# A change to a kernel

A Trainium2 kernel in Tile. Each change is traced through the code before it is run; then its result is given, and at the end why.

## The inputs

From the reference program:

~~~python
D_MODEL = 2048
BATCH = 1
SEQ = 256
DEPTH = 1
HEAD_DIM = 128
ATTN_WIDTH = D_MODEL // 2
N_ATTN_HEADS = ATTN_WIDTH // HEAD_DIM
CONV_WIDTH = D_MODEL - ATTN_WIDTH
CONV_K = 3
IN_WIDTH = 3 * ATTN_WIDTH + 3 * CONV_WIDTH
D_FF = ((8 * D_MODEL // 3 + 255) // 256) * 256
N_MOD = 9
Q_BLOCK = 128
FFN_RES = 0.5
EPS = 1e-6
kernel_name = "hymba_stickbreak_shortconv_macaron_adaln"
_drawn_inputs = setup_inputs
def setup_inputs(seed: int = 0) -> dict:
    key = jax.random.key(seed)
    ks = jax.random.split(key, 13)
    f32 = jnp.float32
    def nrm(k, shape, scale):
        return jax.random.normal(k, shape, f32) * scale
    return {
        "x": nrm(ks[0], (BATCH, SEQ, D_MODEL), 1.0),
        "c": nrm(ks[1], (BATCH, D_MODEL), 1.0),
        "w_ada": nrm(ks[2], (DEPTH, D_MODEL, N_MOD * D_MODEL), 0.5 * D_MODEL ** -0.5),
        "b_ada": nrm(ks[3], (DEPTH, N_MOD * D_MODEL), 0.02),
        "w1_gu": nrm(ks[4], (DEPTH, D_MODEL, 2 * D_FF), D_MODEL ** -0.5),
        "w1_down": nrm(ks[5], (DEPTH, D_FF, D_MODEL), D_FF ** -0.5),
        "w_in": nrm(ks[6], (DEPTH, D_MODEL, IN_WIDTH), D_MODEL ** -0.5),
        "q_norm_w": 1.0 + nrm(ks[7], (DEPTH, HEAD_DIM), 0.02),
        "k_norm_w": 1.0 + nrm(ks[8], (DEPTH, HEAD_DIM), 0.02),
        "conv_w": nrm(ks[9], (DEPTH, CONV_K, CONV_WIDTH), CONV_K ** -0.5),
        "w_out": nrm(ks[10], (DEPTH, D_MODEL, D_MODEL), D_MODEL ** -0.5),
        "w2_gu": nrm(ks[11], (DEPTH, D_MODEL, 2 * D_FF), D_MODEL ** -0.5),
        "w2_down": nrm(ks[12], (DEPTH, D_FF, D_MODEL), D_FF ** -0.5),
    }
def setup_inputs(seed=0):
    import zlib
    import numpy as np
    out = dict(_drawn_inputs(seed))
    spreads = {}
    factors = {'q_norm_w': 28.813, 'k_norm_w': 25.244}
    for name, (base, spread) in spreads.items():
        noise = np.random.default_rng([zlib.crc32(name.encode()), seed]).standard_normal(out[name].shape)
        drawn = base * np.exp(spread * noise) if base else spread * noise
        out[name] = __import__('jax').numpy.asarray(drawn.astype(out[name].dtype))
    for name, factor in factors.items():
        out[name] = (out[name] * factor).astype(out[name].dtype)
    return out
~~~

## The kernel

This version passes the check below. Parts that the changes do not touch are left out, as marked.

~~~python
import math
from collections import deque
from contextlib import ExitStack
import concourse.bass as bass
import concourse.tile as tile
from concourse import mybir
from concourse._compat import with_exitstack
from concourse.masks import make_identity
F32 = mybir.dt.float32
F32R = mybir.dt.float32r
AF = mybir.ActivationFunctionType
ALU = mybir.AluOpType
AX = mybir.AxisListType
P = 128
T = 256
D = 2048
KD = D // P
FF = 5632
H = 8
HD = 128
AW = 1024
EPS = 1e-6
# ... lines 23 to 28 stand in the diff
        self.tc, self.nc = tc, tc.nc
        self.x, self.c, self.out = x[0], c, out[0]
        self.w_ada, self.b_ada = w_ada[0], b_ada
        self.w1_gu, self.w1_down, self.w2_gu, self.w2_down = w1_gu[0], w1_down[0], w2_gu[0], w2_down[0]
        self.w_in, self.w_out = w_in[0], w_out[0]
        self.qn_w, self.kn_w, self.conv_w = q_norm_w, k_norm_w, conv_w[0]
        pool = lambda name, bufs, **kw: ctx.enter_context(tc.tile_pool(name=name, bufs=bufs, **kw))
        self.const = pool("const", 1)
        self.big = pool("big", 6)
# ... lines 38 to 44 stand in the diff
        self.n = 0
        self.later = deque()
    def nm(self, s):
        self.n += 1
        return f"{s}_{self.n}"
    def tmp(self):
        return self.t2.tile([P, 520], F32, tag="t2", name=self.nm("t2"))
    def misc(self):
        return self.psM.tile([P, 512], F32, tag="m", name=self.nm("m"))
    def acc(self):
        return self.psA.tile([P, 2, 512], F32, tag="acc", name=self.nm("acc"))
    def bigt(self, dt=F32R):
        return self.big.tile([P, 4, 2, T], dt, tag="big", name=self.nm("big"))
    def tiny(self, w=8, tag="tiny"):
        return self.small.tile([P, w], F32, tag=f"{tag}{w}", name=self.nm(tag))
    def constants(self):
        nc = self.nc
        self.ident = self.const.tile([P, P], F32, name="ident")
        make_identity(nc, self.ident)
        self.ones = self.const.tile([P, P], F32, name="ones")
        nc.vector.memset(self.ones, 1.0)
        self.epsb = self.const.tile([P, 1], F32, name="epsb")
        nc.vector.memset(self.epsb, EPS)
        self.later_keys = self.const.tile([P, P], F32, name="later_keys")
        nc.gpsimd.memset(self.later_keys, 1.0)
        nc.gpsimd.affine_select(out=self.later_keys, in_=self.later_keys, compare_op=ALU.is_gt, fill=0.0,
                                base=0, pattern=[[-1, P]], channel_multiplier=1)
        self.causal = self.const.tile([P, 384], F32, name="causal")
        nc.gpsimd.memset(self.causal, 0.0)
# ... lines 74 to 94 stand in the diff
        vec = self.const.tile([P, 186], F32, name="vec")
        nc.vector.tensor_copy(vec[:, 0:58], ps[:, 0:58])
        nc.vector.tensor_copy(vec[:, 58:186], ps[:, P:2 * P])
        self.b_lo, self.b_hi = vec[:, 58:186], vec[:, 16:32]
        self.convw = vec[:, 32:56].rearrange("p (k j) -> p k j", j=8)
        self.qw, self.kw = vec[:, 56:57], vec[:, 57:58]
        self.cact = self.const.tile([P, 16], F32, name="cact")
        nc.scalar.activation(self.cact, vec[:, 0:16], AF.Silu)
# ... lines 103 to 150 stand in the diff
        for e in self.later:
            e[0] -= 1
        for e in due:
            e[1]()
# ... lines 155 to 192 stand in the diff
            for kk in range(2):
                for i in range(2):
                    cs = slice((2 * pr + i) * P, (2 * pr + i + 1) * P)
                    o = accs[pr][:, i, :]
                    nc.tensor.matmul(o, hi[:, kk, cs], rhs[kk].rearrange("p a t -> p (a t)"),
                                     start=first and kk == 0, stop=False)
                    nc.tensor.matmul(o[:, 0:T], lo[:, kk, cs], rhs[kk][:, 0, :],
                                     start=False, stop=last and kk == 1)
    def group_T(self, w, rows, c0, rhs_of, finish, before=None):
        state = {}
        out = []
        nu = len(rows)
        def make(u):
            def cons(h, hi, lo):
                first, last = u == 0 and h == 0, u == nu - 1 and h == 1
                if before is not None:
                    before(2 * u + h)
                if first:
                    state["accs"] = [self.acc(), self.acc()]
                self.mm_T(state["accs"], hi, lo, [rhs_of(4 * u + 2 * h + kk) for kk in range(2)], first, last)
                if last:
                    for pr in range(2):
                        finish(pr, state["accs"][pr])
            return cons
        for u in range(nu):
            out.append(self.weights(w, rows[u], c0, make(u)))
        return out
    def half_sum(self, acc, out):
        nc = self.nc
        part = self.tmp()
        p3 = part[:, 0:512].rearrange("p (i t) -> p i t", i=2)
        nc.scalar.copy(p3, acc[:, :, T:2 * T])
        nc.vector.tensor_add(out, acc[:, :, 0:T], p3)
    def split(self, dst, src):
# ... lines 227 to 358 stand in the diff
        def go():
            for tt in range(2):
                ps = self.misc()
                for i in range(2):
                    nc.tensor.transpose(ps[:, i * P:(i + 1) * P], self.xT[:, d0 + i, tt * P:(tt + 1) * P], self.ident)
                o = self.tmp()
                if tt == 0:
                    nc.scalar.copy(o[:, 0:T], ps[:, 0:T])
                else:
# ... lines 368 to 387 stand in the diff
                for tt in range(2):
                    ts = slice(tt * P, (tt + 1) * P)
                    for kk in range(2):
                        hk = self.hS[:, 4 * u + 2 * h + kk]
                        nc.tensor.matmul(acc[:, tt, :], hk[:, 0, ts], hi[:, kk, :], start=first and kk == 0, stop=False)
                        nc.tensor.matmul(acc[:, tt, :], hk[:, 0, ts], lo[:, kk, :], start=False, stop=False)
                        nc.tensor.matmul(acc[:, tt, :], hk[:, 1, ts], hi[:, kk, :], start=False, stop=last and kk == 1)
                if last:
                    finish(acc)
            return cons
        for u in range(4):
            out.append(self.weights(self.w_in, 512 * u, c0, make(u)))
        return out
    def mixer(self):
        nc = self.nc
        self.hooks = deque()
        st = {"mix": {}}
        def heads(dst, gain, hg):
# ... lines 406 to 417 stand in the diff
                    rb = r[:, 4 * tt:4 * tt + 4].rearrange("p (h o) -> p h o", o=1).broadcast_to([P, 4, HD])
                    nc.vector.tensor_mul(t, acc[:, tt, :].rearrange("p (h d) -> p h d", d=HD), rb)
                    qn.append(t)
                def go():
                    for hp in range(2):
                        ps = self.misc()
                        for i in range(2):
                            for tt in range(2):
# ... lines 426 to 432 stand in the diff
                v = st["v"].rearrange("p a t -> p (a t)").rearrange("p (tt c) -> p tt c", tt=2)
# ... lines 434 to 440 stand in the diff
            def fin_c(pr, acc):
                t = self.tmp()
                cst["c", pr] = t[:, 0:512].rearrange("p (i t) -> p i t", i=2)
                self.half_sum(acc, cst["c", pr])
            def fin_u(pr, acc):
                s = self.tmp()
                s3 = s[:, 0:512].rearrange("p (i t) -> p i t", i=2)
                self.half_sum(acc, s3)
                g = self.tmp()[:, 0:516].rearrange("p (i t) -> p i t", i=2)
                nc.vector.memset(g[:, :, 0:2], 0.0)
                nc.vector.tensor_mul(g[:, :, 2:258], s3, cst["c", pr])
                y = self.tmp()[:, 0:512].rearrange("p (i t) -> p i t", i=2)
                for i in range(2):
                    b = 4 * j + 2 * pr + i
                    nc.vector.tensor_scalar_mul(y[:, i, :], g[:, i, 0:T], self.convw[:, 0, b:b + 1])
                    for k in (1, 2):
                        nc.vector.scalar_tensor_tensor(y[:, i, :], g[:, i, k:k + T], self.convw[:, k, b:b + 1], y[:, i, :],
                                                       op0=ALU.mult, op1=ALU.add)
                cst["y", pr] = y
            def fin_b(pr, acc):
                if pr == 0:
                    st["mix"][2 + j] = self.bigt()
                s = self.tmp()
                s3 = s[:, 0:512].rearrange("p (i t) -> p i t", i=2)
                self.half_sum(acc, s3)
                nc.vector.tensor_mul(s3, s3, cst["y", pr])
                self.split(st["mix"][2 + j][:, 2 * pr:2 * pr + 2], s3)
            rows = [512 * u for u in range(4)]
            rhs = lambda k: self.hS[:, k]
            c = 512 * j
# ... lines 471 to 503 stand in the diff
            nc.scalar.activation(e, e, AF.Ln, bias=1.0)
            nc.vector.scalar_tensor_tensor(sp, z, 0.0, e, op0=ALU.max, op1=ALU.add)
            nc.vector.scalar_tensor_tensor(z, z, 0.0, e, op0=ALU.min, op1=ALU.subtract)
            S[h] = (z, sp)
        def tail(h):
            z, sp = S[h]
            ps = self.misc()
            nc.tensor.matmul(ps[:, 0:384], self.later_keys, sp, start=True, stop=False)
            nc.tensor.matmul(ps[:, P:T], self.ones, sp[:, T:384], start=False, stop=True)
            nc.vector.tensor_sub(z, z, ps[:, 0:384])
            nc.scalar.activation(z, z, AF.Exp)
        def values(h):
            a, _ = S[h]
            ps = self.misc()
            v = st["vv"]
            nc.tensor.matmul(ps[:, 0:T], v[:, 0, h * HD:(h + 1) * HD], a[:, 0:T], start=True, stop=False)
            nc.tensor.matmul(ps[:, P:T], v[:, 1, h * HD:(h + 1) * HD], a[:, T:384], start=False, stop=True)
            m = h // 4
            if m not in st["mix"]:
                st["mix"][m] = self.bigt()
# ... lines 524 to 545 stand in the diff
    k = Kern(ctx, tc, *args)
# ... lines 547 to 563 stand in the diff
_OUTS = [((1, T, D), "float32")]
def kernel(**inputs):
    import numpy as _np
    import concourse.bacc as _bacc
    import concourse.tile as _tile
    from concourse import mybir as _mybir
# ... lines 570 to 572 left out
    for name in _INS:
        a = _np.ascontiguousarray(inputs[name])
        arrays[f"in_{name}_dram"] = a
        args.append(nc.dram_tensor(f"in_{name}_dram", a.shape, _mybir.dt.from_np(a.dtype), kind="ExternalInput").ap())
    for i, (shape, dtype) in enumerate(_OUTS):
        dt = _mybir.dt.from_np(_np.dtype(dtype))
        args.append(nc.dram_tensor(f"out_{i}_dram", shape, dt, kind="ExternalOutput").ap())
# ... lines 580 to 584 left out
~~~

## The check

Each version is built for the chip and then run in the instruction-level simulator with its race detector on. The run must end, and the outputs must be finite and agree with the reference within bounds. A version can fail by a data race, a semaphore race, a deadlock, NaN or inf, wrong values, a read of memory that it has not written, or a refusal by the build. The simulator fills memory that was never written with NaN and refuses most reads of bytes that still belong to an earlier tile. Tile gives a tile its slot at its first write; tiles of one tag take their slots in the order in which the code first writes them, while other ready work may be reordered; a deadlock over slots is found when the kernel is built.

## Change 1, to the kernel above

~~~diff
--- before.py
+++ after.py
@@ -23,6 +23,7 @@
 NEG = -1.0e30
 NRAW = 5
 AHEAD = 3
+GROUPS = ((0, 6), (6, 11))
 class Kern:
     def __init__(self, ctx, tc, x, c, w_ada, b_ada, w1_gu, w1_down, w_in, q_norm_w, k_norm_w,
                  conv_w, w_out, w2_gu, w2_down, out):
@@ -38,7 +39,9 @@
         self.rawp = pool("rawp", NRAW)
         self.hip = pool("hip", AHEAD + 1)
         self.lop = pool("lop", AHEAD + 1)
-        self.t2 = pool("t2", 8)
+        self.adap = pool("adap", 2)
+        self.att = pool("att", 3)
+        self.t2 = pool("t2", 7)
         self.small = pool("small", 4)
         self.psA = pool("psA", 3, space=bass.MemoryType.PSUM)
         self.psM = pool("psM", 2, space=bass.MemoryType.PSUM)
@@ -74,21 +77,22 @@
         for o in (0, 256):
             nc.gpsimd.affine_select(out=self.causal[:, o:o + P], in_=self.causal[:, o:o + P], compare_op=ALU.is_gt,
                                     fill=NEG, base=0, pattern=[[1, P]], channel_multiplier=-1)
-        self.quad = self.const.tile([P, 224], F32, name="quad")
-        nc.vector.memset(self.quad, 0.0)
-        nc.vector.tensor_add(self.quad[:, 96:128], self.ident[:, 0:32], self.ident[:, 32:64])
+        self.quad = self.const.tile([P, P], F32, name="quad")
+        nc.vector.tensor_add(self.quad[:, 0:32], self.ident[:, 0:32], self.ident[:, 32:64])
         for q in (2, 3):
-            nc.vector.tensor_add(self.quad[:, 96:128], self.quad[:, 96:128], self.ident[:, 32 * q:32 * q + 32])
+            nc.vector.tensor_add(self.quad[:, 0:32], self.quad[:, 0:32], self.ident[:, 32 * q:32 * q + 32])
+        for q in (1, 2, 3):
+            nc.vector.tensor_copy(self.quad[:, 32 * q:32 * q + 32], self.quad[:, 0:32])
     def vectors(self):
         nc = self.nc
         rows = self.t2.tile([P, 520], F32, tag="t2", name="rows")
         b = self.b_ada.rearrange("o (j p) -> (o j) p", p=P)
-        nc.sync.dma_start(rows[0:16, P:2 * P], self.c.rearrange("o (j p) -> (o j) p", p=P))
-        nc.sync.dma_start(rows[:, 0:P], b[0:P])
-        nc.sync.dma_start(rows[16:32, P:2 * P], b[P:144])
-        nc.sync.dma_start(rows[32:56, P:2 * P], self.conv_w.rearrange("k (j p) -> (k j) p", p=P))
-        nc.sync.dma_start(rows[56:57, P:2 * P], self.qn_w)
-        nc.sync.dma_start(rows[57:58, P:2 * P], self.kn_w)
+        nc.scalar.dma_start(rows[0:16, P:2 * P], self.c.rearrange("o (j p) -> (o j) p", p=P))
+        nc.scalar.dma_start(rows[:, 0:P], b[0:P])
+        nc.scalar.dma_start(rows[16:32, P:2 * P], b[P:144])
+        nc.scalar.dma_start(rows[32:56, P:2 * P], self.conv_w.rearrange("k (j p) -> (k j) p", p=P))
+        nc.scalar.dma_start(rows[56:57, P:2 * P], self.qn_w)
+        nc.scalar.dma_start(rows[57:58, P:2 * P], self.kn_w)
         ps = self.misc()
         nc.tensor.transpose(ps[:, 0:58], rows[0:58, P:2 * P], self.ident[0:58, 0:58])
         nc.tensor.transpose(ps[:, P:2 * P], rows[:, 0:P], self.ident)
@@ -103,48 +107,81 @@
         self.kws = self.const.tile([P, 1], F32, name="kws")
         nc.vector.tensor_scalar_mul(self.kws, self.kw, 1.0 / math.sqrt(HD))
         self.mod = self.const.tile([P, 144], F32, name="mod")
-    def ada_entries(self, sec, post):
+    def ada_chunk(self, sec, ch, state, done=None):
         out = []
-        state = {}
-        def make(k):
+        def make(r):
             def fn(raw):
                 nc = self.nc
-                raw = raw.rearrange("p a b -> p (a b)")
-                if k == 0:
-                    state["acc"] = self.const.tile([P, D], F32, tag="ada", name=self.nm("ada"))
-                    nc.vector.tensor_scalar_mul(state["acc"], raw, self.cact[:, 0:1])
-                else:
-                    nc.vector.scalar_tensor_tensor(state["acc"], raw, self.cact[:, k:k + 1], state["acc"],
-                                                   op0=ALU.mult, op1=ALU.add)
-                if k == KD - 1:
-                    self.ada_sum(sec, state["acc"], post)
+                if r == 0:
+                    state[sec, ch] = self.adap.tile([P, 512], F32, tag="ada", name=self.nm("ada"))
+                acc = state[sec, ch]
+                for a in range(4):
+                    k = 4 * r + a
+                    if k == 0:
+                        nc.vector.tensor_scalar_mul(acc, raw[:, a, :], self.cact[:, 0:1])
+                    else:
+                        nc.vector.scalar_tensor_tensor(acc, raw[:, a, :], self.cact[:, k:k + 1], acc,
+                                                       op0=ALU.mult, op1=ALU.add)
+                if r == 3 and done is not None:
+                    done(ch, acc)
             return fn
-        for k in range(KD):
-            out.append(dict(kind="ada", fn=make(k),
-                            ap=self.w_ada[k * P:(k + 1) * P, sec * D:(sec + 1) * D].rearrange("p (a b) -> p a b", a=4)))
+        c0 = sec * D + 512 * ch
+        for r in range(4):
+            out.append(dict(kind="ada", fn=make(r),
+                            ap=self.w_ada[512 * r:512 * (r + 1), c0:c0 + 512].rearrange("(k p) c -> p k c", p=P)))
         return out
-    def ada_sum(self, sec, acc, post):
-        nc = self.nc
-        val = self.small.tile([P, 64], F32, tag="val", name=self.nm("val"))
-        for q in range(4):
+    def ada_entries(self, sec, post):
+        st = {}
+        def done(ch, acc):
+            nc = self.nc
+            if ch == 0:
+                st["val"] = self.small.tile([P, 64], F32, tag="val", name=self.nm("val"))
             tr = self.tmp()
-            nc.vector.transpose(tr[:, 0:512], acc[:, 512 * q:512 * (q + 1)])
-            nc.vector.reduce_sum(val[:, 16 * q:16 * (q + 1)], tr[:, 0:512].rearrange("p (b e) -> p b e", e=32), axis=AX.X)
+            nc.vector.transpose(tr[:, 0:512], acc)
+            nc.vector.reduce_sum(st["val"][:, 16 * ch:16 * (ch + 1)], tr[:, 0:512].rearrange("p (b e) -> p b e", e=32), axis=AX.X)
+            if ch == 3:
+                self.at(3, pe)
+                self.at(4, finish)
         def pe():
-            ps = self.misc()
-            v = val.rearrange("p (j q) -> p q j", q=4)
+            st["ps"] = self.misc()
+            self.nc.tensor.matmul(st["ps"][:, 0:64], self.quad, st["val"], start=True, stop=True)
+        def finish():
+            ps = st["ps"][:, 0:64].rearrange("p (j q) -> p q j", q=4)
+            o, b = self.mod[:, 16 * sec:16 * (sec + 1)], self.bias_of(sec)
             for q in range(4):
-                nc.tensor.matmul(ps[:, 0:16], self.quad[:, 96 - 32 * q:224 - 32 * q], v[:, q, :], start=(q == 0), stop=(q == 3))
-            o = self.mod[:, 16 * sec:16 * (sec + 1)]
-            b = self.b_lo[:, 16 * sec:16 * (sec + 1)] if sec < 8 else self.b_hi
-            nc.vector.tensor_add(o, ps[:, 0:16], b)
-            if post == "scale":
-                nc.vector.tensor_scalar_add(o, o, 1.0)
-            elif post == "half":
-                nc.vector.tensor_scalar_mul(o, o, 0.5)
-        self.later.append([2, pe])
+                r = slice(32 * q, 32 * q + 32)
+                self.nc.vector.tensor_add(o[r], ps[r, q, :], b[r])
+            self.ada_post(o, post)
+        return [e for ch in range(4) for e in self.ada_chunk(sec, ch, {}, done)]
+    def ada_post(self, o, post):
+        nc = self.nc
+        if post == "scale":
+            nc.vector.tensor_scalar_add(o, o, 1.0)
+        elif post == "half":
+            nc.vector.tensor_scalar_mul(o, o, 0.5)
+    def bias_of(self, sec):
+        return self.b_lo[:, 16 * sec:16 * (sec + 1)] if sec < 8 else self.b_hi
+    def ada_chunk_sum(self, sec, ch, acc):
+        nc = self.nc
+        ps = self.misc()
+        for j in range(4):
+            nc.tensor.matmul(ps[:, j:j + 1], acc[:, j * P:(j + 1) * P], self.ones[:, 0:1], start=True, stop=True)
+        def post():
+            cs = slice(16 * sec + 4 * ch, 16 * sec + 4 * ch + 4)
+            nc.vector.tensor_add(self.mod[:, cs], ps[:, 0:4], self.b_lo[:, cs])
+            self.ada_post(self.mod[:, cs], "scale" if sec % 3 == 1 else "")
+        return post
     def weights(self, w, r0, c0, cons):
         return dict(kind="w", ap=w[r0:r0 + 512, c0:c0 + 512].rearrange("(k p) c -> p k c", p=P), cons=cons)
+    def at(self, delay, fn):
+        self.later.append([delay, fn])
+    def flush(self):
+        while self.later:
+            first = min(e[0] for e in self.later)
+            due = [e for e in self.later if e[0] == first]
+            self.later = deque(e for e in self.later if e[0] > first)
+            for e in due:
+                e[1]()
     def tick(self):
         due = [e for e in self.later if e[0] <= 0]
         self.later = deque(e for e in self.later if e[0] > 0)
@@ -155,38 +192,45 @@
     def run(self, entries):
         nc = self.nc
         pend = deque()
-        raws = {}
-        issued = 0
-        started = False
+        raws = deque()
+        loads = [e for e in entries if e["kind"] != "call"]
+        issued = done = 0
+        def issue():
+            nonlocal issued
+            while issued < min(len(loads), done + NRAW):
+                raw = self.rawp.tile([P, 4, 512], F32, tag="raw", name=self.nm("raw"))
+                nc.sync.dma_start(raw, loads[issued]["ap"])
+                raws.append(raw)
+                issued += 1
         def consume():
-            nonlocal started
             cons, h, hi, lo = pend.popleft()
-            if not started:
-                while self.later:
-                    self.later.popleft()[1]()
-                started = True
             cons(h, hi, lo)
             self.tick()
-        for cur, e in enumerate(entries):
-            while issued < min(len(entries), cur + NRAW):
-                raw = self.rawp.tile([P, 4, 512], F32, tag="raw", name=self.nm("raw"))
-                nc.sync.dma_start(raw, entries[issued]["ap"])
-                raws[issued] = raw
-                issued += 1
-            raw = raws.pop(cur)
+        for e in entries:
+            if e["kind"] == "call":
+                if e.get("flush"):
+                    while pend:
+                        consume()
+                e["fn"]()
+                continue
+            issue()
+            raw = raws.popleft()
+            done += 1
             if e["kind"] == "ada":
                 e["fn"](raw)
                 continue
             for h in range(2):
                 hi = self.hip.tile([P, 2, 512], F32R, tag="hi", name=self.nm("hi"))
                 lo = self.lop.tile([P, 2, 512], F32R, tag="lo", name=self.nm("lo"))
-                nc.scalar.copy(hi, raw[:, 2 * h:2 * h + 2, :])
-                nc.vector.tensor_sub(lo, raw[:, 2 * h:2 * h + 2, :], hi.bitcast(F32))
+                part = raw[:, 2 * h:2 * h + 2, :]
+                nc.scalar.copy(hi, part)
+                nc.vector.tensor_sub(lo, part, hi.bitcast(F32))
                 pend.append((e["cons"], h, hi, lo))
                 if len(pend) > AHEAD:
                     consume()
         while pend:
             consume()
+        self.flush()
     def mm_T(self, accs, hi, lo, rhs, first, last):
         nc = self.nc
         for pr in range(2):
@@ -227,132 +271,187 @@
         nc = self.nc
         nc.scalar.copy(dst[:, :, 0, :], src)
         nc.vector.tensor_sub(dst[:, :, 1, :], src, dst[:, :, 0, :].bitcast(F32))
-    def rstd(self, ss, w, n, tag):
-        nc = self.nc
-        v, s, y, t = (self.tiny(w, tag + i) for i in "vsyt")
-        nc.vector.tensor_scalar(v, ss, 1.0 / n, EPS, op0=ALU.mult, op1=ALU.add)
-        nc.scalar.sqrt(s, v)
-        nc.vector.reciprocal(y, s)
+    def mm_W(self, acc, hi, lo, rhs, first, last):
+        nc = self.nc
+        for kk in range(2):
+            for i in range(4):
+                cs = slice(i * P, (i + 1) * P)
+                o = acc[:, i // 2, T * (i % 2):T * (i % 2 + 1)]
+                f, l = first and kk == 0 and i % 2 == 0, last and kk == 1 and i % 2 == 1
+                nc.tensor.matmul(o, hi[:, kk, cs], rhs[kk][:, 0, :], start=f, stop=False, skip_group_check=True)
+                nc.tensor.matmul(o, hi[:, kk, cs], rhs[kk][:, 1, :], start=False, stop=False, skip_group_check=True)
+                nc.tensor.matmul(o, lo[:, kk, cs], rhs[kk][:, 0, :], start=False, stop=l, skip_group_check=True)
+    def rsqrt(self, y, v, x, scale, t):
+        nc = self.nc
+        nc.scalar.activation(y, x, AF.Ln, bias=self.epsb, scale=scale)
+        nc.vector.tensor_scalar(v, x, scale, EPS, op0=ALU.mult, op1=ALU.add)
+        nc.scalar.activation(y, y, AF.Exp, scale=-0.5)
         nc.vector.tensor_mul(t, y, y)
         nc.vector.scalar_tensor_tensor(t, t, -0.5, v, op0=ALU.mult, op1=ALU.mult)
         nc.vector.scalar_tensor_tensor(y, t, 1.5, y, op0=ALU.add, op1=ALU.mult)
-        return y
-    def norm_start(self):
-        self.ss = self.misc()
-        self.ss_first = True
-    def norm_part(self, ds, sq):
-        nc = self.nc
-        for i, d in enumerate(ds):
-            for tt in range(2):
-                nc.tensor.matmul(self.ss[:, tt:tt + 1], sq[:, i, tt * P:(tt + 1) * P], self.ones[:, 0:1],
-                                 start=self.ss_first, stop=(d == KD - 1), skip_group_check=True)
-                self.ss_first = False
+    def table(self):
+        d = self.tiny(1, "dum")
+        self.nc.scalar.activation(d, self.epsb, AF.Exp)
+    def norm_sum(self, sq, first=False, last=False):
+        nc = self.nc
+        if first:
+            self.ss = self.misc()
+        for i in range(2):
+            nc.tensor.matmul(self.ss[:, 0:T], self.ones, sq[:, i, :], start=first and i == 0, stop=last and i == 1)
     def norm_end(self, sec):
-        nc = self.nc
-        r = self.rstd(self.ss[:, 0:2], 2, D, "nrm")
-        ps = self.misc()
-        for tt in range(2):
-            diag = self.tmp()
-            nc.vector.tensor_scalar_mul(diag[:, 0:P], self.ident, r[:, tt:tt + 1])
-            nc.tensor.matmul(ps[:, tt * P:(tt + 1) * P], self.ones, diag[:, 0:P], start=True, stop=True)
         self.rrow = self.const.tile([P, T], F32, tag="rrow", name=self.nm("rrow"))
-        nc.scalar.copy(self.rrow, ps[:, 0:T])
+        t = self.tmp()
+        self.rsqrt(self.rrow, t[:, 0:T], self.ss[:, 0:T], 1.0 / D, t[:, T:2 * T])
         self.hS = self.const.tile([P, KD, 2, T], F32R, tag="hS", name=self.nm("hS"))
         self.h_done, self.h_sec = 0, sec
+    def scaled(self, k):
+        nc = self.nc
+        xn = self.tmp()[:, 0:512].rearrange("p (i t) -> p i t", i=2)
+        for i in range(2):
+            sc = self.mod[:, 16 * (self.h_sec + 1) + k + i:16 * (self.h_sec + 1) + k + i + 1]
+            nc.vector.scalar_tensor_tensor(xn[:, i, :], self.xT[:, k + i, :], sc, self.rrow, op0=ALU.mult, op1=ALU.mult)
+        return xn
+    def shifted(self, k, xn):
+        nc = self.nc
+        for i in range(2):
+            sh = self.mod[:, 16 * self.h_sec + k + i:16 * self.h_sec + k + i + 1]
+            nc.scalar.activation(self.hS[:, k + i, 0, :], xn[:, i, :], AF.Identity, bias=sh)
+        for i in range(2):
+            sh = self.mod[:, 16 * self.h_sec + k + i:16 * self.h_sec + k + i + 1]
+            nc.vector.scalar_tensor_tensor(self.hS[:, k + i, 1, :], xn[:, i, :], sh, self.hS[:, k + i, 0, :].bitcast(F32),
+                                           op0=ALU.add, op1=ALU.subtract)
     def need_h(self, upto):
-        nc = self.nc
-        while self.h_done < min(upto, KD):
-            k = self.h_done
-            sh, sc = (self.mod[:, 16 * (self.h_sec + i) + k:16 * (self.h_sec + i) + k + 1] for i in range(2))
-            t = self.tmp()
-            xn, hk = t[:, 0:T], t[:, T:2 * T]
-            nc.vector.scalar_tensor_tensor(xn, self.xT[:, k, :], sc, self.rrow, op0=ALU.mult, op1=ALU.mult)
-            nc.scalar.activation(hk, xn, AF.Identity, bias=sh)
-            nc.scalar.copy(self.hS[:, k, 0, :], hk)
-            nc.vector.tensor_sub(self.hS[:, k, 1, :], hk, self.hS[:, k, 0, :].bitcast(F32))
-            self.h_done += 1
-    def h_before(self, j):
-        self.need_h(2 * j + 4)
+        while self.h_sec and self.h_done < min(upto, KD):
+            self.shifted(self.h_done, self.scaled(self.h_done))
+            self.h_done += 2
     def load_x(self):
         nc = self.nc
         self.xT = self.const.tile([P, KD, T], F32, name="xT")
         xs = []
         for tt in range(2):
             xt = self.bigt(F32).rearrange("p a b t -> p (a b t)")
-            nc.sync.dma_start(xt, self.x[tt * P:(tt + 1) * P, :])
+            nc.scalar.dma_start(xt, self.x[tt * P:(tt + 1) * P, :])
             xs.append(xt)
-        for k in range(KD):
+        self.xs = xs
+    def first_norm(self):
+        nc = self.nc
+        for k in range(0, KD, 2):
             ps = self.misc()
-            for tt in range(2):
-                nc.tensor.transpose(ps[:, tt * P:(tt + 1) * P], xs[tt][:, k * P:(k + 1) * P], self.ident)
-            nc.vector.tensor_copy(self.xT[:, k, :], ps[:, 0:T])
-        self.norm_start()
+            for i in range(2):
+                for tt in range(2):
+                    nc.tensor.transpose(ps[:, i * T + tt * P:i * T + (tt + 1) * P],
+                                        self.xs[tt][:, (k + i) * P:(k + i + 1) * P], self.ident)
+            nc.scalar.copy(self.xT[:, k:k + 2, :], ps.rearrange("p (i t) -> p i t", i=2))
+        self.ss = self.acc()[:, 0, :]
         for k in range(0, KD, 2):
-            self.square(k)()
-    def square(self, d0):
-        nc = self.nc
-        sq = self.tmp()[:, 0:512].rearrange("p (i t) -> p i t", i=2)
-        nc.scalar.activation(sq, self.xT[:, d0:d0 + 2, :], AF.Square)
-        return lambda: self.norm_part((d0, d0 + 1), sq)
+            sq = self.tmp()[:, 0:512].rearrange("p (i t) -> p i t", i=2)
+            nc.scalar.activation(sq, self.xT[:, k:k + 2, :], AF.Square)
+            for i in range(2):
+                nc.tensor.matmul(self.ss[:, 0:T], self.ones, sq[:, i, :], start=k + i == 0, stop=k + i == KD - 1)
+        self.norm_end(0)
     def residual(self, d0, acc, gate):
         nc = self.nc
         part = self.tmp()
         p3 = part[:, 0:512].rearrange("p (i t) -> p i t", i=2)
-        nc.scalar.copy(p3, acc[:, :, T:2 * T])
-        for i in range(2):
-            d = d0 + i
-            g = self.mod[:, 16 * gate + d:16 * gate + d + 1]
-            xd = self.xT[:, d, :]
-            nc.vector.scalar_tensor_tensor(xd, acc[:, i, 0:T], g, xd, op0=ALU.mult, op1=ALU.add)
-            nc.vector.scalar_tensor_tensor(xd, p3[:, i, :], g, xd, op0=ALU.mult, op1=ALU.add)
+        g = [self.mod[:, 16 * gate + d:16 * gate + d + 1] for d in (d0, d0 + 1)]
+        if d0 == KD - 2:
+            for i in range(2):
+                nc.scalar.copy(p3[:, i, :], acc[:, i, T:2 * T])
+        else:
+            nc.scalar.copy(p3, acc[:, :, T:2 * T])
+        for src in (acc[:, :, 0:T], p3):
+            for i in range(2):
+                xd = self.xT[:, d0 + i, :]
+                nc.vector.scalar_tensor_tensor(xd, src[:, i, :], g[i], xd, op0=ALU.mult, op1=ALU.add)
     def after_residual(self, d0, next_sec):
+        nc = self.nc
+        last = d0 == KD - 2
         if d0 == 0:
-            self.norm_start()
-        add = self.square(d0)
-        if d0 == KD - 2:
-            while self.later:
-                self.later.popleft()[1]()
-            add()
+            self.ssq = self.const.tile([P, 2, T], F32, tag="ssq", name=self.nm("ssq"))
+            sq = self.ssq
+            self.table()
+        else:
+            sq = self.tmp()[:, 0:512].rearrange("p (i t) -> p i t", i=2)
+        if last:
+            self.flush()
+            self.norm_sum(self.ssq, first=True)
+            for i in range(2):
+                nc.scalar.activation(sq[:, i, :], self.xT[:, d0 + i, :], AF.Square)
+            self.norm_sum(sq, last=True)
             self.norm_end(next_sec)
+            self.need_h(4)
         else:
-            self.later.append([0, add])
+            nc.scalar.activation(sq, self.xT[:, d0:d0 + 2, :], AF.Square)
+            if d0:
+                ssq = self.ssq
+                self.at(0, lambda: nc.vector.tensor_add(ssq, ssq, sq))
     def ffn(self, w_gu, w_down, gate, done):
         nc = self.nc
-        groups = [(0, 3), (3, 6), (6, 9), (9, 11)]
-        out = []
-        for gi, (a, b) in enumerate(groups):
-            ents = []
-            act = {}
+        rows = [512 * u for u in range(4)]
+        act, sil = {}, {}
+        def two():
+            return self.tmp()[:, 0:512].rearrange("p (i t) -> p i t", i=2)
+        def fin_gate(cg):
+            def fin(pr, acc):
+                s3 = two()
+                self.half_sum(acc, s3)
+                nc.scalar.activation(s3, s3, AF.Silu)
+                sil[cg, pr] = s3
+            return fin
+        def fin_up(cg):
+            def fin(pr, acc):
+                if pr == 0:
+                    act[cg] = self.bigt()
+                s3 = two()
+                self.half_sum(acc, s3)
+                nc.vector.tensor_mul(s3, s3, sil[cg, pr])
+                self.split(act[cg][:, 2 * pr:2 * pr + 2], s3)
+            return fin
+        def wide_gate(cg):
+            def fin(acc):
+                for pr in range(2):
+                    s3 = two()
+                    nc.scalar.activation(s3, acc[:, pr, :].rearrange("p (i t) -> p i t", i=2), AF.Silu)
+                    sil[cg, pr] = s3
+            return fin
+        def wide_up(cg):
+            def fin(acc):
+                act[cg] = self.bigt()
+                for pr in range(2):
+                    s3 = two()
+                    nc.vector.tensor_mul(s3, acc[:, pr, :].rearrange("p (i t) -> p i t", i=2), sil[cg, pr])
+                    self.split(act[cg][:, 2 * pr:2 * pr + 2], s3)
+            return fin
+        rhs = lambda k: self.hS[:, k]
+        accs = {}
+        def wide(u, ci, c0, fin):
+            def cons(h, hi, lo):
+                if u == 0 and h == 0:
+                    accs[ci] = self.acc()
+                if ci == 0:
+                    self.need_h(4 * u + 6 + 2 * h)
+                self.mm_W(accs[ci], hi, lo, [rhs(4 * u + 2 * h + kk) for kk in range(2)], u == 0 and h == 0, u == 3 and h == 1)
+                if u == 3 and h == 1:
+                    fin(accs[ci])
+            return self.weights(w_gu, 512 * u, c0, cons)
+        cols = [(0, wide_gate(0)), (FF, wide_up(0)), (512, wide_gate(1))]
+        out = [[wide(u, ci, c0, fin) for u in range(4) for ci, (c0, fin) in enumerate(cols)]]
+        for gi, (a, b) in enumerate(GROUPS):
+            gu, down = [], []
             for cg in range(a, b):
-                st = {}
-                def fin_gate(pr, acc, st=st):
-                    s = self.tmp()
-                    s3 = s[:, 0:512].rearrange("p (i t) -> p i t", i=2)
-                    self.half_sum(acc, s3)
-                    nc.scalar.activation(s3, s3, AF.Silu)
-                    st[pr] = s3
-                def fin_up(pr, acc, st=st, cg=cg, act=act):
-                    if pr == 0:
-                        act[cg] = self.bigt()
-                    s = self.tmp()
-                    s3 = s[:, 0:512].rearrange("p (i t) -> p i t", i=2)
-                    self.half_sum(acc, s3)
-                    nc.vector.tensor_mul(s3, s3, st[pr])
-                    self.split(act[cg][:, 2 * pr:2 * pr + 2], s3)
-                rows = [512 * u for u in range(4)]
-                rhs = lambda k: self.hS[:, k]
-                before = self.h_before if cg == 0 else None
-                ents += self.group_T(w_gu, rows, 512 * cg, rhs, fin_gate, before)
-                ents += self.group_T(w_gu, rows, FF + 512 * cg, rhs, fin_up)
+                if cg > 1:
+                    gu += self.group_T(w_gu, rows, 512 * cg, rhs, fin_gate(cg))
+                if cg > 0:
+                    gu += self.group_T(w_gu, rows, FF + 512 * cg, rhs, fin_up(cg))
             for dg in range(4):
                 def fin(pr, acc, dg=dg, gi=gi):
                     d0 = 4 * dg + 2 * pr
                     self.residual(d0, acc, gate)
-                    if gi == len(groups) - 1:
+                    if gi == len(GROUPS) - 1:
                         done(d0)
-                ents += self.group_T(w_down, [512 * cg for cg in range(a, b)], 512 * dg,
-                                     lambda k, act=act, a=a: act[a + k // 4][:, k % 4], fin)
-            out.append(ents)
+                down += self.group_T(w_down, [512 * cg for cg in range(a, b)], 512 * dg,
+                                     lambda k, a=a: act[a + k // 4][:, k % 4], fin)
+            out += [gu, down]
         return out
     def store(self, d0):
         nc = self.nc
@@ -368,20 +467,19 @@
                     nc.vector.tensor_copy(o[:, 0:T], ps[:, 0:T])
                 nc.sync.dma_start(self.out[tt * P:(tt + 1) * P, d0 * P:(d0 + 2) * P], o[:, 0:T])
         if d0 == KD - 2:
-            while self.later:
-                self.later.popleft()[1]()
+            self.flush()
             go()
         else:
-            self.later.append([0, go])
-    def group_N(self, c0, finish, before=None):
+            self.at(1, go)
+    def group_N(self, c0, finish, wide=False):
         nc = self.nc
         state = {}
         out = []
         def make(u):
             def cons(h, hi, lo):
                 first, last = u == 0 and h == 0, u == 3 and h == 1
-                if before is not None:
-                    before(2 * u + h)
+                if wide:
+                    self.need_h(4 * u + 6 + 2 * h)
                 if first:
                     state["acc"] = self.acc()
                 acc = state["acc"]
@@ -406,12 +504,13 @@
             def finish(acc):
                 if hg == 0 and dst == "q":
                     st["q"], st["k"], st["v"] = (self.bigt(F32).rearrange("p a b t -> p (a b) t") for _ in range(3))
-                ss = self.tiny(8, "hss")
+                ss, v, t8 = self.tiny(8, "hss"), self.tiny(8, "hv"), self.tiny(8, "ht")
+                r = self.tiny(8, "hr")
                 for tt in range(2):
                     sq = self.tmp()
                     nc.scalar.activation(sq[:, 0:512], acc[:, tt, :], AF.Square)
                     nc.vector.reduce_sum(ss[:, 4 * tt:4 * tt + 4], sq[:, 0:512].rearrange("p (h d) -> p h d", d=HD), axis=AX.X)
-                r = self.rstd(ss, 8, HD, "hd")
+                self.rsqrt(r, v, ss, 1.0 / HD, t8)
                 qn = []
                 for tt in range(2):
                     t = self.tmp()[:, 0:512].rearrange("p (h d) -> p h d", d=HD)
@@ -426,7 +525,7 @@
                                 nc.tensor.transpose(ps[:, i * T + tt * P:i * T + (tt + 1) * P], qn[tt][:, 2 * hp + i, :], self.ident)
                         nc.scalar.activation(st[dst][:, 4 * hg + 2 * hp:4 * hg + 2 * hp + 2, :],
                                              ps.rearrange("p (i t) -> p i t", i=2), AF.Copy, scale=gain)
-                self.later.append([1, go])
+                self.at(3, go)
             return finish
         def values(hg):
             def finish(acc):
@@ -434,7 +533,7 @@
                 nc.scalar.copy(v[:, :, 512 * hg:512 * (hg + 1)], acc)
                 if hg == 0:
                     st["vv"] = v
-                self.attention(st, range(4 * hg, 4 * hg + 4))
+                self.attention(st, list(range(4 * hg, 4 * hg + 4)))
             return finish
         def conv(j):
             cst = {}
@@ -471,33 +570,32 @@
             return (self.group_T(self.w_in, rows, 4 * AW + c, rhs, fin_c)
                     + self.group_T(self.w_in, rows, 5 * AW + c, rhs, fin_u)
                     + self.group_T(self.w_in, rows, 3 * AW + c, rhs, fin_b))
-        ents = []
-        for hg in range(2):
-            c = 512 * hg
-            ents += self.group_N(c, heads("q", self.qw, hg), self.h_before if hg == 0 else None)
-            ents += self.group_N(AW + c, heads("k", self.kws, hg))
-            ents += self.group_N(2 * AW + c, values(hg))
+        first = [self.group_N(c, f, c == 0) for c, f in
+                 ((0, heads("q", self.qw, 0)), (AW, heads("k", self.kws, 0)), (2 * AW, values(0)))]
+        ents = [e for u in range(4) for e in (first[0][u], first[1][u], first[2][u])]
+        ents += self.group_N(512, heads("q", self.qw, 1))
+        ents += self.group_N(AW + 512, heads("k", self.kws, 1))
+        ents += self.group_N(2 * AW + 512, values(1))
         for j in range(2):
             ents += conv(j)
-        order = [0, 2, 1, 3]
         for dg in range(4):
             def fin(pr, acc, dg=dg):
                 d0 = 4 * dg + 2 * pr
                 self.residual(d0, acc, 5)
                 self.after_residual(d0, 6)
-            ents += self.group_T(self.w_out, [512 * m for m in order], 512 * dg,
-                                 lambda k: st["mix"][order[k // 4]][:, k % 4], fin)
+            ents += self.group_T(self.w_out, [512 * m for m in range(4)], 512 * dg,
+                                 lambda k: st["mix"][k // 4][:, k % 4], fin)
         return ents
     def attention(self, st, heads):
         nc = self.nc
-        heads = list(heads)
         S = {}
         def scores(h):
             ps = self.misc()
             q, k = st["q"][:, h, :], st["k"][:, h, :]
             nc.tensor.matmul(ps[:, 0:T], k[:, 0:P], q, start=True, stop=True)
             nc.tensor.matmul(ps[:, T:384], k[:, P:T], q[:, P:T], start=True, stop=True)
-            z, e, sp = (self.tmp()[:, 0:384] for _ in range(3))
+            z, e, sp = (self.att.tile([P, 384], F32, tag=n, name=self.nm(n), bufs=b)
+                        for n, b in (("z", 3), ("e", 1), ("sp", 3)))
             nc.vector.tensor_add(z, ps[:, 0:384], self.causal)
             nc.scalar.activation(e, z, AF.Abs)
             nc.scalar.activation(e, e, AF.Exp, scale=-1.0)
@@ -524,22 +622,42 @@
             dst = st["mix"][m][:, h % 4]
             nc.scalar.copy(dst[:, 0, :], ps[:, 0:T])
             nc.vector.tensor_sub(dst[:, 1, :], ps[:, 0:T], dst[:, 0, :].bitcast(F32))
-        at = 1
-        n = len(heads)
-        for s in range(n + 2):
-            for stage, h in ((values, s - 2), (tail, s - 1), (scores, s)):
-                if 0 <= h < n:
-                    self.later.append([at, lambda stage=stage, h=heads[h]: stage(h)])
-                    at += 1
-def spread(main, extra, n=None):
-    n = len(main) if n is None else n
+        order = ((scores, 0), (scores, 1), (tail, 0), (scores, 2), (tail, 1), (values, 0), (scores, 3), (tail, 2),
+                 (values, 1), (tail, 3), (values, 2), (values, 3))
+        for n, (stage, i) in enumerate(order):
+            self.at(6 + 2 * n, lambda stage=stage, h=heads[i]: stage(h))
+def spread(main, extra, a, b):
     out, e = [], 0
     for i, m in enumerate(main):
         out.append(m)
-        while e < len(extra) and e * n < (i + 1) * len(extra):
+        while a <= i < b and e < len(extra) and e * (b - a) < (i + 1 - a) * len(extra):
             out.append(extra[e])
             e += 1
-    return out + extra[e:]
+    assert e == len(extra)
+    return out
+def start(k, wide):
+    ents = []
+    state = {}
+    def call(fn):
+        return dict(kind="call", flush=True, fn=fn)
+    for ch in range(4):
+        sc, sh = (k.ada_chunk(sec, ch, state) for sec in (1, 0))
+        def scale(ch=ch):
+            state["post"] = k.ada_chunk_sum(1, ch, state[1, ch])
+        def shift(ch=ch):
+            post = k.ada_chunk_sum(0, ch, state[0, ch])
+            xn = [k.scaled(4 * ch + 2 * i) for i in range(2)]
+            post()
+            for i in range(2):
+                k.shifted(4 * ch + 2 * i, xn[i])
+        part = sc + sh
+        if ch:
+            w = wide[3 * ch - 3:3 * ch]
+            part = part[:1] + w[0:1] + part[1:4] + w[1:2] + part[4:6] + w[2:3] + part[6:]
+        else:
+            part = part[:3] + [call(k.first_norm)] + part[3:]
+        ents += part[:-1] + [call(scale)] + part[-1:] + [call(lambda: state["post"]()), call(shift)]
+    return ents + wide[9:]
 @with_exitstack
 def build(ctx: ExitStack, tc: tile.TileContext, *args):
     ctx.enter_context(tc.manual_schedule())
@@ -547,17 +665,15 @@
     k.constants()
     k.vectors()
     k.load_x()
-    k.norm_end(0)
     ada = {s: k.ada_entries(s, p) for s, p in enumerate(
         ["", "scale", "half", "", "scale", "", "", "scale", "half"])}
     f1 = k.ffn(k.w1_gu, k.w1_down, 2, lambda d0: k.after_residual(d0, 3))
     mix = k.mixer()
     f2 = k.ffn(k.w2_gu, k.w2_down, 8, k.store)
-    ents = ada[0] + ada[1]
-    ents += spread(f1[0], ada[2], 20)
-    ents += spread(f1[1] + f1[2] + f1[3], ada[3] + ada[4] + ada[5], 90)
-    ents += spread(mix, ada[6] + ada[7], 52)
-    ents += spread(f2[0], ada[8], 20) + f2[1] + f2[2] + f2[3]
+    ents = start(k, f1[0])
+    ents += spread(f1[1] + f1[2] + f1[3] + f1[4], ada[2] + ada[3] + ada[4] + ada[5] + ada[6][:8], 0, 106)
+    ents += spread(mix, ada[6][8:] + ada[7], 14, 56)
+    ents += f2[0] + spread(f2[1], ada[8], 0, 30) + f2[2] + f2[3] + f2[4]
     k.run(ents)
 _INS = ["x", "c", "w_ada", "b_ada", "w1_gu", "w1_down", "w_in", "q_norm_w", "k_norm_w", "conv_w", "w_out",
         "w2_gu", "w2_down"]
~~~

### Trace

1. The diff, in order.
 - `GROUPS` is added. New pools: `adap` (2), `att` (3, with per-tag `bufs`). `t2` goes from 8 to 7.
 - `quad` becomes [P,128], periodic by 32. The `vectors` loads move to the scalar queue.
 - The ada sums become 512-column chunks, with `pe`/`finish` delayed, or `ada_chunk_sum` with ones.
 - `flush`/`at` are added, and `run` gains "call" entries.
 - `mm_W` is new. `rsqrt` goes by Ln/Exp. The norm becomes a ones matmul into [P,256]. hS is built in pairs, and the `ssq` tile is new.
 - The FFN starts with three interleaved wide groups, then groups of 6 and 5. The mixer's first three groups interleave.
 - Attention moves to `att` with delays 6+2n. `w_out` order is 0..3. `spread` takes a window, and `start` is new.

2. Space, in bytes per partition.
 - const: ident, ones, later_keys and quad 2048; causal 1536; vec 768; cact 64; epsb and kws 64; mod 576; rrow 1024; hS 32768; xT 16384; ssq 2048. Sum 57280.
 - big 49152, rawp 40960, hip and lop 32768, adap 4096, att 7·1536 = 10752, t2 7·2080 = 14560, small 1024 + 5·128 = 1664.
 - Total 211232, against about 208 KiB. It fits by about 1,600. PSUM is 3·2+2 = 8 banks, unchanged.

3. Ada values. `raw[:, a, :]` holds rows 512r+128a+p, and `k = 4*r + a` picks that silu column. In `start`, the matmul with `acc[:, j*P:(j+1)*P]` stationary puts column 128j+m at [m,j], the layout of `mod`. The four start/stop matmuls share a bank, but each start clears bits and not data, as the Trainium skill's PSUM page says, and none accumulates later. In `ada_entries`, val[32q+i, 16ch+b] holds part of d = 32(16ch+b)+i. `quad` sums the four quadrants to every m, and `ps[r, q, :]` picks jj = 4j+q. That gives d = 128j+32q+i, correct. The slices start at 32q on all operands.

4. Order in `start`. Chunk 0: sc entries 0..2, `first_norm`, sc 3, sh 0..2, `scale`, sh 3, post, `shift`. Scale modulation is written by post before `k.scaled`, and shift by `post()` before `k.shifted`. Is hS read early? Wide u=0 sits in ch=1 and reads k 0..3, written by ch=0's shift; u=1 in ch=2 reads 4..7; u=3 is `wide[9:]`, after ch=3. Calls flush `pend` first. `need_h` is inert because `self.h_sec` is 0. Both adap tiles are read by their sums before the next chunk's tiles are written.

5. `mm_W` bits. Bank i//2: i=0 with kk=0 starts and clears the bank; i=1's first matmul has start False on clear bits and so overwrites; later ones add. Is i=0's data harmed? No other start hits that bank in the group. The three products match hi·hi, hi·lo, lo·hi. The stop falls on the bank's last matmul, with the group check skipped.

6. acc slots. The wide phase holds exactly 3. `first_norm`'s acc is last read in `rsqrt`, before wide begins. In f2 and the mixer, the two accs of the previous group are read in the last `fin` before the next group's `self.acc()`. `group_T` after wide needs 2, and all wide accs are read in their `fin`.

7. big slots (6). The xs pair dies at `first_norm`; acts 0..5 fill 6; act 6 is written after the first down group has read them. Mixer: q, k, v, mix0, mix1, mix2 make six. mix3 would be the seventh: is q free? Counting halves, q finishes at t1, v at t5, q1 at t13, k1 at t21, v1 at t29. The second attention's last stage runs at t57, while conv 1's `fin_b` comes at t77. q and k are free by then, so the slot exists.

8. Delays. q's `go` runs at t4 and k's at t6; attention 0's first `scores` comes at t11. q1 and k1 go at t16 and t24; second scores at t35. First attention ends at t33. att: the fourth z comes after `(values, 0)`, the fourth sp after `(tail, 0)`, and e is local to scores. No slot cycle there.

9. t2 (7). Heads: four qn is the peak. Conv u: c0, c1, s, part, or c0, c1, s, g: four, plus an ada transpose between. FFN: two sil, s3, part. Residual: part and two sq, whose adds run in the same tick. All stay below seven.

10. misc (2). `pe` keeps a bank until `finish`, one tick later; any other user in that gap needs one at a time. `after_residual` at d0=14 calls `self.flush()` before taking `ss`, so a pending `finish` closes first.

11. Spread windows. f1 tail is 36+24+40+20 = 120 entries, window 106, 72 extras; section 2 is complete near entry 24, its first gate use near 42. Sections 3..5 are complete near 94. Mixer has 64 entries, 24 extras in 14..56; section 7 is flushed before `norm_end(6)`. f2[1] has 36, window 30. At i=b-1 the loop condition emits everything, so the assert holds.

12. Norm. `ssq` starts with d0=0's square, 2..12 are added, and 14 goes in by `norm_sum(sq, last=True)`. The ones matmul sums partitions onto every row, giving `rrow` directly. `rsqrt` keeps v = x·scale+EPS and takes one Newton step: (1.5 − 0.5·y²·v)·y. `epsb` is written in `constants`. The one-buffer hS and rrow are rewritten only after their last readers. `need_h(4)` then `4*u + 6 + 2*h` stays ahead of reads at 4u+2h+1.

13. `run`. At most five raws are outstanding; the sixth waits on raw 0, whose readers are issued already. hip and lop keep four, one consumed each time. The `dum` tile is written and never read, harmless to values. DMA from the scalar queue is HWDGE and plain, legal.

14. Weighing. No certain fault was met. The riskiest access is mix3's slot against q/k, closed by `self.at(6 + 2 * n, ...)` ending at t57 ahead of t77. What remains is the space margin of about 1,600 bytes and the builder's acceptance of per-tile `bufs`. The forecast is that the version passes.

Verdict before the run: it passes the check (chance of passing: 82 in 100).

### Result

The version passed the check.

## Why change 1 passed

A near version deadlocked:

~~~text
DeadlockException: Deadlock detected!
Tile ada_252_2274 (needed by I-2275, InstTensorScalarPtr from kernel.py::117) is waiting for a slot of tag 'ada' of pool 'const' (bufs=1); all of that tag's slots are held by ada_126_1209.
Tile raw_253_2276 (needed by I-2277, InstDMACopy from kernel.py::214) is waiting for a slot of tag 'raw' of pool 'rawp' (bufs=6); all of that tag's slots are held by raw_230_2122, raw_231_2125, raw_241_2182, raw_244_2222, raw_246_2226, raw_251_2272.
If the tiles on a line above must be live at the same time, raise bufs= for their tag or give some of them another tag.
  line 714, in kernel: with _tile.TileContext(nc) as tc:
~~~

From that version to this one (the hunks that bear on the fault; 3 others are left out):

~~~diff
--- before.py
+++ after.py
@@ -39,6 +39,8 @@
         self.rawp = pool("rawp", NRAW)
         self.hip = pool("hip", AHEAD + 1)
+        self.lop = pool("lop", AHEAD + 1)
+        self.adap = pool("adap", 2)
         self.att = pool("att", 3)
-        self.t2 = pool("t2", 8)
+        self.t2 = pool("t2", 7)
         self.small = pool("small", 4)
         self.psA = pool("psA", 3, space=bass.MemoryType.PSUM)
@@ -106,24 +108,50 @@
         nc.vector.tensor_scalar_mul(self.kws, self.kw, 1.0 / math.sqrt(HD))
         self.mod = self.const.tile([P, 144], F32, name="mod")
-    def ada_entries(self, sec, post):
+    def ada_chunk(self, sec, ch, state, done=None):
         out = []
-        state = {}
-        def make(k):
+        def make(r):
             def fn(raw):
                 nc = self.nc
-                raw = raw.rearrange("p a b -> p (a b)")
-                if k == 0:
-                    state["acc"] = self.const.tile([P, D], F32, tag="ada", name=self.nm("ada"))
-                    nc.vector.tensor_scalar_mul(state["acc"], raw, self.cact[:, 0:1])
-                else:
-                    nc.vector.scalar_tensor_tensor(state["acc"], raw, self.cact[:, k:k + 1], state["acc"],
-                                                   op0=ALU.mult, op1=ALU.add)
-                if k == KD - 1:
-                    self.ada_sum(sec, state["acc"], post)
+                if r == 0:
+                    state[sec, ch] = self.adap.tile([P, 512], F32, tag="ada", name=self.nm("ada"))
+                acc = state[sec, ch]
+                for a in range(4):
+                    k = 4 * r + a
+                    if k == 0:
+                        nc.vector.tensor_scalar_mul(acc, raw[:, a, :], self.cact[:, 0:1])
+                    else:
+                        nc.vector.scalar_tensor_tensor(acc, raw[:, a, :], self.cact[:, k:k + 1], acc,
+                                                       op0=ALU.mult, op1=ALU.add)
+                if r == 3 and done is not None:
+                    done(ch, acc)
             return fn
-        for k in range(KD):
-            out.append(dict(kind="ada", fn=make(k),
-                            ap=self.w_ada[k * P:(k + 1) * P, sec * D:(sec + 1) * D].rearrange("p (a b) -> p a b", a=4)))
+        c0 = sec * D + 512 * ch
+        for r in range(4):
+            out.append(dict(kind="ada", fn=make(r),
+                            ap=self.w_ada[512 * r:512 * (r + 1), c0:c0 + 512].rearrange("(k p) c -> p k c", p=P)))
         return out
+    def ada_entries(self, sec, post):
+        st = {}
+        def done(ch, acc):
+            nc = self.nc
+            if ch == 0:
+                st["val"] = self.small.tile([P, 64], F32, tag="val", name=self.nm("val"))
+            tr = self.tmp()
+            nc.vector.transpose(tr[:, 0:512], acc)
+            nc.vector.reduce_sum(st["val"][:, 16 * ch:16 * (ch + 1)], tr[:, 0:512].rearrange("p (b e) -> p b e", e=32), axis=AX.X)
+            if ch == 3:
+                self.at(3, pe)
+                self.at(4, finish)
+        def pe():
+            st["ps"] = self.misc()
+            self.nc.tensor.matmul(st["ps"][:, 0:64], self.quad, st["val"], start=True, stop=True)
+        def finish():
+            ps = st["ps"][:, 0:64].rearrange("p (j q) -> p q j", q=4)
+            o, b = self.mod[:, 16 * sec:16 * (sec + 1)], self.bias_of(sec)
+            for q in range(4):
+                r = slice(32 * q, 32 * q + 32)
+                self.nc.vector.tensor_add(o[r], ps[r, q, :], b[r])
+            self.ada_post(o, post)
+        return [e for ch in range(4) for e in self.ada_chunk(sec, ch, {}, done)]
     def ada_post(self, o, post):
         nc = self.nc
@@ -134,44 +162,4 @@
     def bias_of(self, sec):
         return self.b_lo[:, 16 * sec:16 * (sec + 1)] if sec < 8 else self.b_hi
-    def ada_sum(self, sec, acc, post):
-        nc = self.nc
-        val = self.small.tile([P, 64], F32, tag="val", name=self.nm("val"))
-        st = {}
-        def fold(q):
-            tr = self.tmp()
-            nc.vector.transpose(tr[:, 0:512], acc[:, 512 * q:512 * (q + 1)])
-            nc.vector.reduce_sum(val[:, 16 * q:16 * (q + 1)], tr[:, 0:512].rearrange("p (b e) -> p b e", e=32), axis=AX.X)
-        def pe():
-            st["ps"] = self.misc()
-            nc.tensor.matmul(st["ps"][:, 0:64], self.quad, val, start=True, stop=True)
-        def post_():
-            ps = st["ps"][:, 0:64].rearrange("p (j q) -> p q j", q=4)
-            o, b = self.mod[:, 16 * sec:16 * (sec + 1)], self.bias_of(sec)
-            for q in range(4):
-                r = slice(32 * q, 32 * q + 32)
-                nc.vector.tensor_add(o[r], ps[r, q, :], b[r])
-            self.ada_post(o, post)
-        for q in range(4):
-            self.at(q, lambda q=q: fold(q))
-        self.at(7, pe)
-        self.at(8, post_)
-    def ada_chunk(self, sec, ch, acc):
-        out = []
-        def make(r):
-            def fn(raw):
-                nc = self.nc
-                for a in range(4):
-                    k = 4 * r + a
-                    if k == 0:
-                        nc.vector.tensor_scalar_mul(acc(), raw[:, a, :], self.cact[:, 0:1])
-                    else:
-                        nc.vector.scalar_tensor_tensor(acc(), raw[:, a, :], self.cact[:, k:k + 1], acc(),
-                                                       op0=ALU.mult, op1=ALU.add)
-            return fn
-        c0 = sec * D + 512 * ch
-        for r in range(4):
-            out.append(dict(kind="ada", fn=make(r),
-                            ap=self.w_ada[512 * r:512 * (r + 1), c0:c0 + 512].rearrange("(k p) c -> p k c", p=P)))
-        return out
     def ada_chunk_sum(self, sec, ch, acc):
         nc = self.nc
@@ -234,8 +222,9 @@
             for h in range(2):
                 hi = self.hip.tile([P, 2, 512], F32R, tag="hi", name=self.nm("hi"))
+                lo = self.lop.tile([P, 2, 512], F32R, tag="lo", name=self.nm("lo"))
                 part = raw[:, 2 * h:2 * h + 2, :]
                 nc.scalar.copy(hi, part)
-                nc.vector.tensor_sub(part.bitcast(F32R), part, hi.bitcast(F32))
-                pend.append((e["cons"], h, hi, part.bitcast(F32R)))
+                nc.vector.tensor_sub(lo, part, hi.bitcast(F32))
+                pend.append((e["cons"], h, hi, lo))
                 if len(pend) > AHEAD:
                     consume()
~~~

The riskiest place is the hand-over of the `ada` accumulator. A new tile takes its slot at its first write, so where no other slot of its tag is free, every read of the old tile must be issued before that write. That rule comes from the stated Tile behaviour and the message.

Here `done(ch, acc)` runs inside the last entry of a chunk and issues `nc.vector.transpose(tr[:, 0:512], acc)` at once. Only `pe` and `finish` are delayed, and they read `val` and `ps`. In `start` two accumulators are live, and `adap` has two slots. Both are summed before the next chunk. The kernel before the change was safe with one buffer, because `ada_sum` transposed at `k == KD - 1`.

The near version kept one `const` slot but queued `self.at(q, lambda q=q: fold(q))`. The near version's `spread` call is not printed; if it matched this one's, 72 extras over 106 entries, extra 15 follows entry 22 and extra 16 follows entry 23. One entry lies between, so there are two ticks. `fold(2)` and `fold(3)` are still queued when the next section's `tensor_scalar_mul` asks for the slot. That fits `ada_252_2274` waiting on `ada_126_1209`; that these are sections 2 and 3 is likely.

The `raw_253_2276` wait is likely downstream. Keeping the low half in `part` also held raws until their matmuls, which `lop` ends.

On a chip. No chip run of this version is shown, and a pass in the simulator leaves that open.

The trace in hindsight. The forecast was right. Step 4 came closest to the deciding point. It closed the `adap` hand-over in `start`, but never said that `done` transposes immediately for the spread sections, where the near version failed. Step 11 checked when the sections finish, not the gap between them. Step 14 named the `mix` slot as the riskiest, though its counts (t57 before t77) hold. The space sum of 211232 bytes and the margin of about 1,600 recount correctly. Step 14's doubt about per-tile `bufs` was a guess about the builder. The pass settles that doubt, and shows that the build found the space.

To carry over. When an accumulator's readers are deferred by ticks while its tag has few slots and `tc.manual_schedule()` fixes the order, count the ticks between the last write of one tile and the first write of the next tile that finds no other slot of its tag free, and check that every read of the old tile is issued in that gap.
